# A change to a kernel

A Trainium2 kernel in Tile for eight cores. Each change is traced through the code before it is run; then its result is given, and at the end why.

## The inputs

From the reference program:

~~~python
D_MODEL = 1024
BATCH = 1
SEQ = 512
DEPTH = 1
GLA_HEADS = 4
GLA_DK = 128
GLA_DV = 256
GLA_RANK = 16
GLA_TAU = 16.0
GLA_CHUNK = 64
MOBA_HEADS = 8
MOBA_DH = 64
MOBA_BLOCK = 256
MOBA_TOPK = 3
MOBA_Q_CHUNK = 16
REL_BUCKETS = 32
REL_MAX_DIST = 128
D_FF = 2816
CONV_W = 3
EPS = 1e-6
N_BRANCHES = 2
NEG_INF = -1e30
GLA_QK_W = GLA_HEADS * GLA_DK
GLA_V_W = GLA_HEADS * GLA_DV
MOBA_W = MOBA_HEADS * MOBA_DH
IN_SPLITS = (GLA_QK_W, GLA_QK_W, GLA_V_W, GLA_V_W, GLA_RANK, MOBA_W, MOBA_W, MOBA_W, N_BRANCHES * D_MODEL)
D_IN = 2 * GLA_QK_W + 2 * GLA_V_W + GLA_RANK + 3 * MOBA_W + N_BRANCHES * D_MODEL
kernel_name = 'gla_moba_gated_hybrid'
_drawn_inputs = setup_float32
def setup_float32(seed: int = 0) -> dict:
    key = jax.random.key(0)
    ks = jax.random.split(key, 16)
    def nrm(k, shape, scale):
        return jax.random.normal(k, shape, jnp.float32) * scale
    return {
        'x': nrm(ks[0], (BATCH, SEQ, D_MODEL), 1.0),
        'rel_bias': nrm(ks[1], (REL_BUCKETS, MOBA_HEADS), 0.5),
        'norm_mix': 1.0 + nrm(ks[2], (DEPTH, D_MODEL), 0.05),
        'w_in': nrm(ks[3], (DEPTH, D_MODEL, D_IN), D_MODEL ** -0.5),
        'w_lr_up': nrm(ks[4], (DEPTH, GLA_RANK, GLA_QK_W), GLA_RANK ** -0.5),
        'b_forget': 1.0 + nrm(ks[5], (DEPTH, GLA_QK_W), 0.5),
        'gla_out_norm': 1.0 + nrm(ks[6], (DEPTH, GLA_V_W), 0.05),
        'w_branch_gla': nrm(ks[7], (DEPTH, GLA_V_W, D_MODEL), GLA_V_W ** -0.5),
        'w_branch_moba': nrm(ks[8], (DEPTH, MOBA_W, D_MODEL), MOBA_W ** -0.5),
        'w_out': nrm(ks[9], (DEPTH, D_MODEL, D_MODEL), D_MODEL ** -0.5),
        'norm_ffn': 1.0 + nrm(ks[10], (DEPTH, D_MODEL), 0.05),
        'w_up': nrm(ks[11], (DEPTH, D_MODEL, 2 * D_FF), D_MODEL ** -0.5),
        'conv_w': nrm(ks[12], (DEPTH, CONV_W, 2 * D_FF), CONV_W ** -0.5),
        'conv_b': nrm(ks[13], (DEPTH, 2 * D_FF), 0.02),
        'w_down': nrm(ks[14], (DEPTH, D_FF, D_MODEL), D_FF ** -0.5),
        'norm_final': 1.0 + nrm(ks[15], (D_MODEL,), 0.05),
    }
def setup_float32(seed=0):
    import zlib
    import numpy as np
    out = dict(_drawn_inputs(seed))
    spreads = {}
    factors = {'gla_out_norm': 3.16, 'conv_b': 4.025}
    for name, (base, spread) in spreads.items():
        noise = np.random.default_rng([zlib.crc32(name.encode()), seed]).standard_normal(out[name].shape)
        drawn = base * np.exp(spread * noise) if base else spread * noise
        out[name] = jnp.asarray(drawn.astype(out[name].dtype))
    for name, factor in factors.items():
        out[name] = (out[name] * factor).astype(out[name].dtype)
    return out
def setup_inputs():
    return {k: jnp.asarray(v).astype(jnp.bfloat16) for k, v in setup_float32(0).items()}
~~~

## The kernel

This version passes the check below.

~~~python
import numpy as np
import ml_dtypes
import concourse.bass as bass
from concourse import mybir
BF = mybir.dt.bfloat16
F32 = mybir.dt.float32
ACT = mybir.ActivationFunctionType
OP = mybir.AluOpType
AX = mybir.AxisListType
CHIP = ("core_a", "core_b", "hbm")
GROUP = [list(range(8))]
D = 1024
T = 512
FF = 352
DFF = 2816
EPS = 1e-6
O_Q, O_K, O_V, O_R, O_A, O_QB, O_KB, O_VB, O_G = 0, 512, 1024, 2048, 3072, 3088, 3600, 4112, 4624
FCH = ((0, 128), (128, 128), (256, 96))
def input_shard_spec():
    return {
        "rel_bias": (None, CHIP),
        "w_lr_up": (None, None, ("core_a", "core_b")),
        "b_forget": (None, ("core_a", "core_b")),
        "gla_out_norm": (None, CHIP),
        "norm_final": ("hbm",),
        "w_down": (None, None, "hbm"),
    }
def _bucket(d):
    n = np.maximum(d, 0)
    nf = np.maximum(n, 1).astype(np.float32)
    large = 16 + (np.log(nf / np.float32(16)) / np.float32(np.log(8.0)) * 16).astype(np.int32)
    return np.where(n < 16, n, np.minimum(large, 31))
def _tables():
    p = np.arange(128)
    ident = np.eye(128, dtype=np.float32)
    anti = ident[::-1].copy()
    mask = ((p[:, None] <= p[None, :]) & (p[:, None] // 64 == p[None, :] // 64)).astype(np.float32)
    a = np.concatenate([ident, anti, mask], axis=1)
    hot = np.zeros((33, 640), np.float32)
    u = np.arange(640)
    dist = 511 - u
    b = _bucket(dist)
    for i in range(640):
        hot[b[i] if dist[i] >= 0 else 32, i] = 1.0
    return a.astype(ml_dtypes.bfloat16), hot.astype(ml_dtypes.bfloat16)
def kernel(tc, ins, outs):
    nc = tc.nc
    out = outs[0]
    x, w_in = ins["x"], ins["w_in"]
    ca, chot = _tables()
    t_a = nc.inline_tensor(ca, name="cst_a")
    t_h = nc.inline_tensor(chot, name="cst_hot")
    SYNC = mybir.DependencyInfo(mybir.DependencyClass.Sync, mybir.DependencyReason.DATA)
    NOSYNC = mybir.DependencyInfo(mybir.DependencyClass.NoSync, mybir.DependencyReason.DATA)
    def after(i, j, info=None):
        tc.add_manual_dep(i.ins, j.ins.name, info or SYNC, reason="order")
    with (
        tc.sbuf_pool(name="sb", bufs=1) as sb,
        tc.psum_pool(name="pg", bufs=4) as pg,
        tc.psum_pool(name="pm", bufs=4) as pm,
        tc.tile_pool(name="dr", bufs=1, space=bass.MemoryType.DRAM) as dr,
    ):
        def G(shape, dt=F32):
            return pg.tile(shape, dt, name="g")
        def M(shape, dt=F32):
            return pm.tile(shape, dt, name="m")
        def S(shape, dt, name, tag=None):
            return sb.tile(shape, dt, name=name, tag=tag or name)
        def table(name, prev):
            p = nc.scalar.preload_act_table_set(name)
            after(p, prev, NOSYNC)
            return p
        hot = S([33, 640], BF, "hot")
        relb = S([33, 1], BF, "relb")
        nc.vector.memset(relb[:], -1e30)
        xt = S([128, 4, D], BF, "xt")
        for t in range(4):
            nc.sync.dma_start(out=xt[:, t, :], in_=x[0, t * 128:(t + 1) * 128, :])
        cst = S([128, 3, 128], BF, "cst")
        nc.scalar.dma_start(out=cst[:], in_=t_a[:, :].rearrange("p (a b) -> p a b", a=3))
        nc.sync.dma_start(out=hot[:], in_=t_h[:, :])
        nc.gpsimd.dma_start(out=relb[0:32, :], in_=ins["rel_bias"][:, :])
        ident, anti, mask = (cst[:, i, :] for i in range(3))
        vr = S([18, 128], BF, "vr")
        vdma = nc.scalar.dma_start(out=vr[0:8, :], in_=ins["norm_mix"][0].rearrange("(a b) -> a b", b=128))
        nc.gpsimd.dma_start(out=vr[8:16, :], in_=ins["norm_ffn"][0].rearrange("(a b) -> a b", b=128))
        nc.gpsimd.dma_start(out=vr[16:17, :], in_=ins["b_forget"][:, :])
        nc.gpsimd.dma_start(out=vr[17:18, :], in_=ins["gla_out_norm"][:, :])
        wlr = S([128, 128], BF, "wlr")
        nc.vector.memset(wlr[:], 0.0)
        for q in range(4):
            nc.gpsimd.dma_start(out=wlr[32 * q:32 * q + 16, :], in_=ins["w_lr_up"][0])
        pid = nc.sync.partition_id()
        half = nc.sync.snap(pid // 2)
        apid = nc.scalar.partition_id()
        agrp = nc.scalar.snap(apid // 2 * 2)
        ahh = nc.scalar.snap(apid % 2)
        wv = w_in[0].rearrange("(k p) n -> p k n", p=128)
        chain, gate = [], []
        def bulk(dst, src):
            i = nc.sync.dma_start(out=dst, in_=src)
            if gate:
                after(i, gate[-1])
            if len(chain) > 2:
                after(i, chain[-3])
            chain.append(i)
        def wslice(name, off, w):
            t = S([128, 8, w], BF, name)
            bulk(t[:], wv[:, :, bass.ds(off, w)])
            return t
        wA = S([128, 8, 32], BF, "wA")
        nc.vector.memset(wA[:], 0.0)
        bulk(wA[:, :, 0:16], wv[:, :, O_A:O_A + 16])
        wK = wslice("wK", half * 128 + O_K, 128)
        wB = S([128, 8, 128], BF, "wB")
        bulk(wB[:, :, 0:64], wv[:, :, bass.ds(pid * 64 + O_QB, 64)])
        bulk(wB[:, :, 64:128], wv[:, :, bass.ds(pid * 64 + O_KB, 64)])
        wQ = wslice("wQ", half * 128 + O_Q, 128)
        wV = S([128, 8, 192], BF, "wV")
        bulk(wV[:, :, 0:128], wv[:, :, bass.ds(pid * 128 + O_V, 128)])
        bulk(wV[:, :, 128:192], wv[:, :, bass.ds(pid * 64 + O_VB, 64)])
        wR = wslice("wR", pid * 128 + O_R, 128)
        xo = S([64, D], BF, "xo")
        wG = wslice("wG", pid * 256 + O_G, 256)
        bulk(xo[:], x[0, bass.ds(pid * 64, 64), :])
        Wb = S([64, 8, D], BF, "Wb")
        vb = ins["w_branch_moba"][0].rearrange("(r p) n -> p r n", p=64)
        for i in range(2):
            bulk(Wb[:, 4 * i:4 * i + 4, :], vb[:, 4 * i:4 * i + 4, :])
        Wa = S([128, 8, D], BF, "Wa")
        Wo = S([128, 8, D], BF, "Wo")
        va, vo = (ins[n][0].rearrange("(k p) n -> p k n", p=128) for n in ("w_branch_gla", "w_out"))
        def load_wo(i):
            bulk(Wo[:, 2 * i:2 * i + 2, :], vo[:, 2 * i:2 * i + 2, :])
        for i in range(4):
            bulk(Wa[:, 2 * i:2 * i + 2, :], va[:, 2 * i:2 * i + 2, :])
        load_wo(0)
        load_wo(1)
        cw = S([8, FF], BF, "cw")
        for ab in range(2):
            nc.sync.dma_start(out=cw[ab * 4:ab * 4 + 3, :], in_=ins["conv_w"][0, :, bass.ds(pid * FF + ab * DFF, FF)])
            nc.sync.dma_start(out=cw[ab * 4 + 3:ab * 4 + 4, :], in_=ins["conv_b"][:, bass.ds(pid * FF + ab * DFF, FF)])
        gfin = S([128, 512], BF, "gfin")
        nc.sync.dma_start(out=gfin[:], in_=ins["norm_final"][:].unsqueeze(0).broadcast_to([128, 512]))
        Wu = S([128, 8, 2 * FF], BF, "Wu")
        vu = ins["w_up"][0].rearrange("(k p) n -> p k n", p=128)
        Wd = S([128, 3, 8, 512], BF, "Wd")
        vd = ins["w_down"][0].rearrange("(r f) n -> f r n", f=FF)
        def load_wu():
            for i in range(2):
                for ab in range(2):
                    bulk(Wu[:, 4 * i:4 * i + 4, ab * FF:(ab + 1) * FF],
                         vu[:, 4 * i:4 * i + 4, bass.ds(pid * FF + ab * DFF, FF)])
        def load_wd(j):
            f0, m = FCH[j]
            for i in range(2):
                bulk(Wd[0:m, j, 4 * i:4 * i + 4, :], vd[f0:f0 + m, 4 * i:4 * i + 4, :])
        zt = S([128, 512], BF, "zt")
        nc.vector.memset(zt[:], 0.0)
        eps = S([128, 1], F32, "eps")
        nc.vector.memset(eps[:], EPS)
        c80 = S([128, 1], F32, "c80")
        nc.vector.memset(c80[:], 80.0)
        onec = S([128, 1], F32, "onec")
        nc.vector.memset(onec[:], 1.0)
        ones256 = S([128, 128], BF, "ones256")
        nc.vector.memset(ones256[:], 1.0 / 256)
        ones1 = S([128, 128], BF, "ones1")
        nc.vector.memset(ones1[:], 1.0)
        smask = S([128, 8, 64], F32, "smask")
        nc.gpsimd.memset(smask[:], 1.0)
        nc.gpsimd.memset(smask[:, :, 0:1], 0.0)
        def warm(pool, n, dep=None):
            w = pool([128, 512])
            for q in range(n):
                i = nc.tensor.matmul(w[:], zt[:, 0:128], zt[:], start=True, stop=True)
                if dep is not None and q == 0:
                    after(i, dep, NOSYNC)
        x1s = S([64, 8, 64], BF, "x1s")
        x1r = S([64, 8, 64], BF, "x1r")
        xrs = S([128, 8, 64], BF, "xrs")
        xrr = S([128, 8, 64], BF, "xrr")
        xgs = S([128, 8, 2, 64], BF, "xgs")
        xgr = S([128, 8, 2, 64], BF, "xgr")
        x3s = S([128, 8, 64], BF, "x3s")
        x3r = S([128, 8, 64], BF, "x3r")
        x2b = S([128, 8, 64], BF, "x2b")
        hr = S([128, 2, 8, 4, 64], BF, "hr")
        r2s = S([128, 64], BF, "r2s")
        rr2 = S([128, 8, 64], BF, "rr2")
        gss = [S([m, 8, 128], BF, f"gs{j}", tag=("wG", "wV", "wK")[j]) for j, (_, m) in enumerate(FCH)]
        grs = [S([m, 8, 128], BF, f"gr{j}") for j, (_, m) in enumerate(FCH)]
        ys = S([128, 512], BF, "ys")
        yss = S([128, 2], F32, "yss")
        ysr = S([128, 8, 2], F32, "ysr")
        yr = S([128, 8, 512], BF, "yr")
        ET = mybir.EngineType
        HAND = {ET.PE, ET.Activation, ET.DVE}
        hand = tc.manual_schedule(engines=HAND)
        hand.__enter__()
        after(nc.scalar.preload_act_table_set("natural_log_exp_and_others"), vdma, NOSYNC)
        bvec = S([1, 640], BF, "bvec")
        pbs = []
        ss = S([128, 8], F32, "ss")
        rs = S([128, 4], F32, "rs")
        junkv = S([128, D], BF, "junkv")
        junk = S([128, D], BF, "junk")
        hT = S([128, 8, T], BF, "hT")
        pt = [M([128, 2, T], BF) for _ in range(4)]
        def sqa(t, lo, hi, col):
            nc.scalar.activation(junk[:, lo:hi], xt[:, t, lo:hi], ACT.Square, accum_out=ss[:, col:col + 1])
        def sqv(t, lo, hi, col):
            nc.vector.scalar_tensor_tensor(out=junkv[:, lo:hi], in0=xt[:, t, lo:hi], scalar=1.0, in1=xt[:, t, lo:hi],
                                           op0=OP.mult, op1=OP.mult, accum_out=ss[:, col:col + 1])
        def rstd(t):
            nc.scalar.activation(rs[:, t:t + 1], ss[:, t:t + 1], ACT.Ln, bias=eps[:], scale=1.0 / D)
            nc.scalar.activation(rs[:, t:t + 1], rs[:, t:t + 1], ACT.Exp, scale=-0.5)
        def norm(t):
            nc.vector.tensor_scalar(out=xt[:, t, :], in0=xt[:, t, :], scalar1=rs[:, t:t + 1], scalar2=None, op0=OP.mult)
            for k in range(8):
                nc.tensor.transpose(pt[k // 2][:, k % 2, t * 128:(t + 1) * 128], xt[:, t, k * 128:(k + 1) * 128], ident)
        sqa(0, 0, D, 0)
        rstd(0)
        sqv(1, 0, D, 1)
        pv = G([128, 18], BF)
        vec = S([128, 18], F32, "vec")
        nc.tensor.transpose(pv[:], vr[:], ident[0:18, 0:18])
        norm(0)
        sqa(2, 0, D, 2)
        rstd(1)
        rstd(2)
        norm(1)
        sqv(3, 512, D, 4)
        sqa(3, 0, 512, 3)
        norm(2)
        nc.vector.tensor_tensor(out=ss[:, 3:4], in0=ss[:, 3:4], in1=ss[:, 4:5], op=OP.add)
        warm(G, 2)
        rstd(3)
        nc.vector.tensor_copy(out=vec[:], in_=pv[:])
        gmix, gffn, bfg, gno = vec[:, 0:8], vec[:, 8:16], vec[:, 16:17], vec[:, 17:18]
        norm(3)
        warm(G, 2)
        pA, pK = G([128, T]), M([128, T])
        def mm(p, w, k, m=128):
            nc.tensor.matmul(p[0:m, :], w[:, k, 0:m], hT[:, k, :], start=(k == 0), stop=(k == 7))
        for k in range(8):
            if k in (1, 3, 5):
                nc.scalar.activation(hT[:, k, :], pt[k // 2][:, k % 2, :], ACT.Copy, scale=gmix[:, k:k + 1])
            else:
                nc.vector.tensor_scalar(out=hT[:, k, :], in0=pt[k // 2][:, k % 2, :], scalar1=gmix[:, k:k + 1],
                                        scalar2=None, op0=OP.mult)
        for rd in range(2):
            for q in range(4):
                k = 4 * rd + q
                nc.tensor.matmul(pA[32 * q:32 * q + 32, :], wA[:, k, :], hT[:, k, :], start=(rd == 0), stop=(rd == 1))
            for k in range(4 * rd, 4 * rd + 4):
                mm(pK, wK, k)
        alr = S([128, T], BF, "alr")
        nc.scalar.copy(out=alr[:], in_=pA[:])
        for o, w in ((0, 512), (512, 128)):
            pbs.append(G([1, w]))
            nc.tensor.matmul(pbs[-1][:], relb[:], hot[:, o:o + w], start=True, stop=True)
            nc.vector.tensor_copy(out=bvec[:, o:o + w], in_=pbs[-1][:])
        bd = dr.tile([1, 640], BF, name="bd")
        nc.gpsimd.dma_start(out=bd[:], in_=bvec[:])
        Bt = S([128, 512], BF, "Bt")
        bap = bd[:]
        nc.gpsimd.dma_start(out=Bt[:], in_=bass.AP(bap.tensor, bap.offset, [[1, 128], [1, 512]]))
        pz = G([128, T])
        nc.tensor.matmul(pz[:], wlr[:], alr[:], start=True, stop=True)
        pQB = M([128, T])
        for k in range(8):
            mm(pQB, wB, k)
        z1 = S([128, T], F32, "z1")
        nc.scalar.activation(z1[:], pz[:], ACT.Abs, bias=bfg)
        z4 = S([128, T], F32, "z4")
        nc.vector.tensor_scalar(out=z4[:], in0=pz[:], scalar1=bfg, scalar2=0.0, op0=OP.add, op1=OP.min)
        nc.scalar.activation(z1[:], z1[:], ACT.Exp, scale=-1.0)
        nc.scalar.activation(z1[:], z1[:], ACT.Ln, bias=onec[:])
        qb = S([64, T], BF, "qb")
        nc.vector.tensor_tensor(out=z4[:], in0=z4[:], in1=z1[:], op=OP.subtract)
        cb = S([128, T], F32, "cb")
        nc.vector.tensor_tensor_scan(out=cb[:], data0=smask[:].rearrange("p a b -> p (a b)"), data1=z4[:],
                                     initial=0.0, op0=OP.mult, op1=OP.add)
        nc.scalar.activation(qb[:], pQB[0:64, :], ACT.Copy, scale=0.125)
        kb = S([64, T], BF, "kb")
        nc.scalar.copy(out=kb[:], in_=pQB[64:128, :])
        pQ = G([128, T])
        for k in range(8):
            mm(pQ, wQ, k)
        vv = S([128, 4, 192], BF, "vv")
        pvs = []
        for t2 in range(2):
            p = M([128, 2, 192])
            for tt in range(2):
                t = t2 * 2 + tt
                for k in range(8):
                    nc.tensor.matmul(p[:, tt, :], hT[:, k, t * 128:(t + 1) * 128], wV[:, k, :], start=(k == 0), stop=(k == 7))
            if t2 == 1:
                enb = S([128, T], F32, "enb")
                nc.scalar.activation(enb[:], cb[:], ACT.Exp, scale=-1.0 / 16)
                eb = S([128, T], F32, "eb")
                nc.scalar.activation(eb[:], cb[:], ACT.Exp, scale=1.0 / 16)
                eb3 = eb[:].rearrange("p (c i) -> p c i", i=64)
            pvs.append(p)
        for t2 in range(2):
            nc.scalar.copy(out=vv[:, t2 * 2:t2 * 2 + 2, :], in_=pvs[t2][:])
        kd = S([128, T], BF, "kd")
        nc.vector.tensor_tensor(out=kd[:], in0=pK[:], in1=enb[:], op=OP.mult)
        ke = S([128, 8, 64], BF, "ke")
        nc.vector.tensor_tensor(out=ke[:], in0=kd[:].rearrange("p (c i) -> p c i", i=64),
                                in1=eb3[:, :, 63:64].broadcast_to([128, 8, 64]), op=OP.mult)
        qd = S([128, T], BF, "qd")
        nc.vector.scalar_tensor_tensor(out=qd[:], in0=pQ[:], scalar=128.0 ** -0.5, in1=eb[:], op0=OP.mult, op1=OP.mult)
        with tc.collective(replica_groups=GROUP, sems=12,
                           shared_outs=[x1r[:], xrr[:], xgr[:], x3r[:], hr[:], rr2[:], grs[0][:], grs[1][:], grs[2][:], yr[:], ysr[:]]) as cc:
            def a2a(i, dst, src, pat="R p S f -> S p R f"):
                inc = cc.remote_dma_broadcast_einops(dst, src, remote_sem=cc.sems[i], rearrange=pat)
                cc.wait_inc(cc.sems[i], inc, acquire=[dst])
            def ag(i, dst, src, pat):
                inc = cc.remote_dma_broadcast_einops(dst, src, remote_sem=cc.sems[i], repeat=pat)
                cc.wait_inc(cc.sems[i], inc, acquire=[dst])
            pk = G([128, 4, 128], BF)
            for t in range(4):
                nc.tensor.transpose(pk[:, t, :], ke[:].rearrange("p c i -> p (c i)")[:, t * 128:(t + 1) * 128], ident)
            ket = S([128, 4, 128], BF, "ket")
            nc.scalar.copy(out=ket[:], in_=pk[:])
            pat = G([128, 4, 128])
            for t in range(4):
                nc.tensor.matmul(pat[:, t, :], kd[:, t * 128:(t + 1) * 128], qd[:, t * 128:(t + 1) * 128], start=True, stop=True)
            at = S([128, 4, 128], BF, "at")
            nc.vector.scalar_tensor_tensor(out=at[:], in0=pat[:], scalar=3e38, in1=mask.unsqueeze(1).broadcast_to([128, 4, 128]),
                                           op0=OP.min, op1=OP.mult)
            nmx = S([128, 4], F32, "nmx")
            sm = S([128, 4], F32, "sm")
            rsm = S([128, 4], F32, "rsm")
            P = [S([128, 128 * (i + 1)], BF, f"P{i}") for i in range(4)]
            PT = [S([128, 128 * (i + 1)], BF, f"PT{i}") for i in range(4)]
            pS = [None] * 4
            def scores(i):
                n = 128 * (i + 1)
                pS[i] = M([128, T])
                nc.tensor.matmul(pS[i][:, 0:n], qb[:, i * 128:(i + 1) * 128], kb[:, 0:n], start=True, stop=False)
                nc.tensor.matmul(pS[i][:, 0:n], anti, Bt[:, 512 - n:512], start=False, stop=True)
            def smax(i):
                n = 128 * (i + 1)
                nc.vector.tensor_reduce(out=nmx[:, i:i + 1], in_=pS[i][:, 0:n], axis=AX.X, op=OP.max, negate=True)
                return nc.scalar.activation(P[i][:], pS[i][:, 0:n], ACT.Exp, bias=nmx[:, i:i + 1], accum_out=sm[:, i:i + 1])
            def pnorm(i):
                nc.vector.reciprocal(out=rsm[:, i:i + 1], in_=sm[:, i:i + 1])
                nc.vector.tensor_scalar(out=P[i][:], in0=P[i][:], scalar1=rsm[:, i:i + 1], scalar2=None, op0=OP.mult)
            pU = [G([128, 4, 128]) for _ in range(2)]
            scores(0)
            scores(1)
            for t in range(4):
                for par in range(2):
                    b = par * 64
                    nc.tensor.matmul(pU[par][:, t, :], ket[b:b + 64, t, :], vv[b:b + 64, t, 0:128], start=True, stop=True,
                                     tile_position=(b, 0))
            St = S([128, 8, 128], BF, "St", tag="wQ")
            def state(c):
                nc.vector.scalar_tensor_tensor(out=St[:, c + 1, :], in0=St[:, c, :], scalar=eb[:, c * 64 + 63:c * 64 + 64],
                                               in1=pU[c % 2][:, c // 2, :], op0=OP.mult, op1=OP.add)
            pOa = G([128, T])
            pR = G([128, T])
            for k in range(8):
                mm(pR, wR, k)
            rr = S([128, T], F32, "rr", tag="enb")
            nc.scalar.activation(rr[:], pR[:], ACT.Relu, bias=c80[:])
            nc.scalar.activation(rr[:], rr[:], ACT.Exp, scale=-1.0, bias=c80[:])
            nc.scalar.activation(rr[:], rr[:], ACT.Ln, bias=onec[:])
            nc.scalar.activation(rr[:], rr[:], ACT.Exp, scale=-1.0)
            nc.vector.tensor_copy(out=St[:, 1, :], in_=pU[0][:, 0, :])
            for c in range(1, 7):
                state(c)
            for t in range(4):
                nc.tensor.matmul(pOa[:, t * 128:(t + 1) * 128], vv[:, t, 0:128], at[:, t, :], start=True, stop=False)
                for par in range(2):
                    c = 2 * t + par
                    if c:
                        nc.tensor.matmul(pOa[:, c * 64:(c + 1) * 64], St[:, c, :], qd[:, c * 64:(c + 1) * 64],
                                         start=False, stop=(par == 1))
            scores(2)
            scores(3)
            smax(0)
            smax(1)
            nc.vector.tensor_copy(out=x3s[:], in_=pOa[:].rearrange("p (s f) -> p s f", f=64))
            a2a(2, x3r[:], x3s[:])
            smax(2)
            nc.vector.scalar_tensor_tensor(out=xrs[:], in0=pR[:].rearrange("p (s f) -> p s f", f=64), scalar=gno,
                                           in1=rr[:].rearrange("p (s f) -> p s f", f=64), op0=OP.mult, op1=OP.mult)
            a2a(1, xrr[:], xrs[:])
            gate.append(cc.last_trigger)
            load_wo(2)
            load_wo(3)
            smax(3)
            for i in range(4):
                pnorm(i)
            pG = [M([128, T]), G([128, T])]
            def gate_mm(j, ks):
                for k in ks:
                    nc.tensor.matmul(pG[j][:], wG[:, k, j * 128:(j + 1) * 128], hT[:, k, :], start=(k == 0), stop=(k == 7))
            pO = M([128, T])
            pTa, pTb = M([128, 768], BF), M([128, T], BF)
            pT = [pTa[:, 0:128], pTa[:, 128:384], pTa[:, 384:768], pTb[:]]
            def ptr(i):
                for kc in range(i + 1):
                    nc.tensor.transpose(pT[i][:, kc * 128:(kc + 1) * 128], P[i][:, kc * 128:(kc + 1) * 128], ident)
                nc.vector.tensor_copy(out=PT[i][:], in_=pT[i])
            def pvm(i):
                for kc in range(i + 1):
                    nc.tensor.matmul(pO[0:64, i * 128:(i + 1) * 128], vv[:, kc, 128:192], PT[i][:, kc * 128:(kc + 1) * 128],
                                     start=(kc == 0), stop=(kc == i))
            gate_mm(0, range(8))
            gate_mm(1, range(4))
            for i in range(3):
                ptr(i)
            osq = S([128, 8, 64], BF, "osq", tag="z4")
            nc.scalar.activation(osq[:], x3r[:], ACT.Square)
            pms = G([128, 4, 64])
            o4 = osq[:].rearrange("p (h two) f -> p h two f", two=2)
            nc.tensor.matmul(pms[:], ones256[:], o4[:, :, 0, :], start=True, stop=False)
            nc.tensor.matmul(pms[:], ones256[:], o4[:, :, 1, :], start=False, stop=True)
            ptr(3)
            for i in range(4):
                pvm(i)
            gate_mm(1, range(4, 8))
            rms = S([128, 4, 64], F32, "rms")
            nc.scalar.activation(rms[:], pms[:], ACT.Ln, bias=eps[:])
            rmb = S([128, 4, 64], BF, "rmb")
            nc.scalar.activation(rmb[:], rms[:], ACT.Exp, scale=-0.5)
            nc.scalar.preload_act_table_set("silu_and_others")
            orr = S([128, 8, 64], BF, "orr")
            nc.vector.tensor_tensor(out=orr[:], in0=x3r[:], in1=xrr[:], op=OP.mult)
            oa = S([128, 8, 64], BF, "oa")
            for par in range(2):
                nc.vector.tensor_tensor(out=oa[:].rearrange("p (h two) f -> p h two f", two=2)[:, :, par, :],
                                        in0=orr[:].rearrange("p (h two) f -> p h two f", two=2)[:, :, par, :],
                                        in1=rmb[:], op=OP.mult)
            nc.vector.tensor_copy(out=x1s[:], in_=pO[0:64, :].rearrange("p (s f) -> p s f", f=64))
            a2a(0, x1r[:], x1s[:])
            for j in range(2):
                nc.scalar.activation(xgs[:, :, j, :], pG[j][:].rearrange("p (s f) -> p s f", f=64), ACT.Tanh, scale=0.5)
            a2a(3, xgr[:], xgs[:], "R p S j f -> S p R j f")
            gate.append(cc.last_trigger)
            load_wu()
            gh = S([128, 16, 64], BF, "gh", tag="wR")
            tA = S([128, 8, 64], BF, "tA")
            tB = S([128, 8, 64], BF, "tB")
            mx = S([128, 8, 64], BF, "mx")
            pAo = [G([128, 4, 64]) for _ in range(2)]
            for hh in range(2):
                for m in range(4):
                    for r in range(8):
                        nc.tensor.matmul(pAo[hh][:, m, :], Wa[:, r, (4 * hh + m) * 128:(4 * hh + m + 1) * 128], oa[:, r, :],
                                         start=(r == 0), stop=(r == 7))
            pB = G([128, 8, 64])
            for m in range(8):
                for r in range(8):
                    nc.tensor.matmul(pB[:, m, :], Wb[:, r, m * 128:(m + 1) * 128], x1r[:, r, :], start=(r == 0), stop=(r == 7))
            nc.vector.tensor_scalar(out=gh[:], in0=xgr[:].rearrange("p r j f -> p (r j) f"), scalar1=0.5, scalar2=0.5,
                                    op0=OP.mult, op1=OP.add)
            for hh in range(2):
                sl = slice(4 * hh, 4 * hh + 4)
                nc.vector.tensor_tensor(out=tA[:, sl, :], in0=gh[:, sl, :], in1=pAo[hh][:], op=OP.mult)
            for hh in range(2):
                sl = slice(4 * hh, 4 * hh + 4)
                nc.vector.tensor_tensor(out=tB[:, sl, :], in0=gh[:, 8 + 4 * hh:12 + 4 * hh, :], in1=pB[:, sl, :], op=OP.mult)
                nc.vector.tensor_tensor(out=mx[:, sl, :], in0=tA[:, sl, :], in1=tB[:, sl, :], op=OP.add)
            pX = [G([128, 4, 64]) for _ in range(2)]
            for h in range(2):
                nc.tensor.matmul(pX[h][:].rearrange("p m f -> p (m f)"), zt[:, 0:128], zt[:, 0:256], start=True, stop=False)
                for m in range(4):
                    nc.tensor.matmul(pX[h][:, m, :], xo[:, (4 * h + m) * 128:(4 * h + m + 1) * 128], ident[0:64, 0:64],
                                     start=False, stop=False)
            for kh in range(2):
                for m in range(8):
                    for k in range(4 * kh, 4 * kh + 4):
                        lm = nc.tensor.matmul(pX[m // 4][:, m % 4, :], Wo[:, k, m * 128:(m + 1) * 128], mx[:, k, :], start=False,
                                              stop=(m % 4 == 3 and k == 7))
            nc.scalar.preload_act_table_set("natural_log_exp_and_others")
            xsq = S([128, 8, 64], BF, "xsq")
            for hh in range(2):
                sl = slice(4 * hh, 4 * hh + 4)
                nc.vector.tensor_copy(out=x2b[:, sl, :], in_=pX[hh][:])
                xq = nc.scalar.activation(xsq[:, sl, :], x2b[:, sl, :], ACT.Square)
                ag(4 + hh, hr[:, hh], x2b[:, sl, :], "R p k f -> S p R k f")
            pm2 = G([128, 64])
            for k in range(8):
                nc.tensor.matmul(pm2[:], ones1[:], xsq[:, k, :], start=(k == 0), stop=(k == 7))
            r2 = S([128, 64], F32, "r2")
            nc.scalar.activation(r2[:], pm2[:], ACT.Ln, bias=eps[:], scale=1.0 / D)
            re = nc.scalar.activation(r2s[:], r2[:], ACT.Exp, scale=-0.5)
            ag(6, rr2[:], r2s[:], "R p f -> S p R f")
            gate.append(cc.last_trigger)
            for j in range(3):
                load_wd(j)
            rrf = rr2[:].rearrange("p r f -> p (r f)")
            for k in range(8):
                nc.vector.tensor_scalar(out=Wu[:, k, :], in0=Wu[:, k, :], scalar1=gffn[:, k:k + 1], scalar2=None, op0=OP.mult)
            tl = nc.scalar.preload_act_table_set("silu_and_others")
            pcv = G([128, 3, 8], BF)
            for j, (f0, m) in enumerate(FCH):
                nc.tensor.transpose(pcv[0:m, j, :], cw[:, f0:f0 + m], ident[0:8, 0:8])
            cv = S([128, 3, 8], F32, "cv")
            nc.vector.tensor_copy(out=cv[:, 0:2, :], in_=pcv[:, 0:2, :])
            nc.vector.tensor_copy(out=cv[0:96, 2, :], in_=pcv[0:96, 2, :])
            warm(M, 5, lm)
            hq = S([128, 8, 512], BF, "hq", tag="hT")
            hk = [hr[:, k // 4, :, k % 4, :] for k in range(8)]
            x2p = S([128, 4, 2, 64], BF, "x2p", tag="kb")
            xc = nc.scalar.copy(out=x2p[:].rearrange("p q r f -> p r q f"),
                                in_=hr[:, bass.ds(ahh, 1), bass.ds(agrp, 2), :, :].rearrange("p a r q f -> p (a r) q f"))
            after(xc, tl, NOSYNC)
            def up(j, ab, p, ks=range(8), lo=0, hi=T):
                f0, m = FCH[j]
                for k in ks:
                    w = Wu[:, k, ab * FF + f0:ab * FF + f0 + m]
                    if j == 0:
                        nc.tensor.matmul(p[0:m, :], w, hk[k], start=(k == 0), stop=(k == 7))
                    else:
                        nc.tensor.matmul(p[0:m, 0:hi - lo], w, hq[:, k, lo:hi], start=(k == 0), stop=(k == 7))
            def coef(j, ab, i):
                return cv[0:FCH[j][1], j, ab * 4 + i:ab * 4 + i + 1]
            def conv2(j, ab, p, u, lo=0, hi=T, o=0):
                m = FCH[j][1]
                nc.scalar.activation(u[0:m, lo:hi], p[0:m, lo - o:hi - o], ACT.Identity, bias=coef(j, ab, 3), scale=coef(j, ab, 2))
            def conv1(j, ab, p, u, ub, lo=0, hi=T, o=0):
                m = FCH[j][1]
                l1 = max(lo, 1)
                nc.vector.scalar_tensor_tensor(out=u[0:m, l1:hi], in0=p[0:m, l1 - 1 - o:hi - 1 - o], scalar=coef(j, ab, 1),
                                               in1=u[0:m, l1:hi], op0=OP.mult, op1=OP.add)
                if lo == 0:
                    nc.gpsimd.tensor_copy(out=ub[0:m, 0:2], in_=u[0:m, 0:2])
            def conv0(j, ab, p, u, ub, lo=0, hi=T, o=0):
                m = FCH[j][1]
                l2 = max(lo, 2)
                nc.vector.scalar_tensor_tensor(out=ub[0:m, l2:hi], in0=p[0:m, l2 - 2 - o:hi - 2 - o], scalar=coef(j, ab, 0),
                                               in1=u[0:m, l2:hi], op0=OP.mult, op1=OP.add)
            def silu(j, ub):
                sg = S([128, T], BF, f"sg{j}", tag=f"sg{j % 2}")
                m = FCH[j][1]
                nc.scalar.activation(sg[0:m, :], ub[0:m, :], ACT.Silu)
                return sg
            def prod(j, sg, ub, sl, dup):
                m = FCH[j][1]
                g4 = gss[j][:].rearrange("p (g h) f -> p g h f", h=2)
                s4 = sg[0:m, :].rearrange("p (s f) -> p s f", f=128)
                b4 = ub[0:m, :].rearrange("p (s f) -> p s f", f=128)
                n = sl.stop - sl.start
                if dup:
                    nc.vector.tensor_tensor(out=g4[:, sl], in0=s4[:, sl].unsqueeze(2).broadcast_to([m, n, 2, 128]),
                                            in1=b4[:, sl].unsqueeze(2).broadcast_to([m, n, 2, 128]), op=OP.mult)
                else:
                    nc.vector.tensor_tensor(out=g4[:, sl, 0, :], in0=s4[:, sl], in1=b4[:, sl], op=OP.mult)
                    nc.gpsimd.tensor_copy(out=g4[:, sl, 1, :], in_=g4[:, sl, 0, :])
            def utile(j, ab, tag):
                return (S([128, T], F32, f"u{j}{ab}", tag=tag), S([128, T], BF, f"ub{j}{ab}", tag=f"ub{j % 2}{ab}"))
            def scale_h(eng, k):
                eng.tensor_tensor(out=hq[:, k, :].rearrange("p (r f) -> p r f", f=64), in0=hk[k], in1=rr2[:], op=OP.mult)
            hand.__exit__(None, None, None)
            hand = tc.manual_schedule(engines=HAND | {ET.Pool})
            hand.__enter__()
            p0 = [M([128, T]) for _ in range(2)]
            up(0, 0, p0[0], range(4))
            up(0, 1, p0[1], range(2))
            up(0, 0, p0[0], range(4, 8))
            up(0, 1, p0[1], range(2, 8))
            v0 = S([128, T], BF, "v0", tag="z1")
            v1 = S([128, T], F32, "v1", tag="z4")
            for k in (5, 6, 7):
                scale_h(nc.gpsimd, k)
            for k in range(4):
                scale_h(nc.vector, k)
            nc.vector.tensor_tensor(out=v0[:], in0=p0[0][:], in1=rrf, op=OP.mult)
            scale_h(nc.vector, 4)
            ub00 = S([128, T], BF, "ub00")
            w1, w0 = S([128, T], BF, "w1", tag="cb"), S([128, T], BF, "w0", tag="eb")
            conv2(0, 0, v0, ub00)
            nc.scalar.activation(w1[:], v0[:], ACT.Copy, scale=coef(0, 0, 1))
            nc.scalar.activation(w0[:], v0[:], ACT.Copy, scale=coef(0, 0, 0))
            nc.vector.tensor_tensor(out=v1[:], in0=p0[1][:], in1=rrf, op=OP.mult)
            nc.vector.tensor_tensor(out=ub00[:, 1:T], in0=ub00[:, 1:T], in1=w1[:, 0:T - 1], op=OP.add)
            nc.vector.tensor_tensor(out=ub00[:, 2:T], in0=ub00[:, 2:T], in1=w0[:, 0:T - 2], op=OP.add)
            u01, ub01 = utile(0, 1, "junk")
            conv2(0, 1, v1, u01)
            sg0 = silu(0, ub00)
            conv1(0, 1, v1, u01, ub01)
            conv0(0, 1, v1, u01, ub01)
            prod(0, sg0, ub01, slice(0, 4), False)
            a2a(7, grs[0][:], gss[0][:])
            p1 = [M([128, T]) for _ in range(2)]
            up(1, 0, p1[0])
            up(1, 1, p1[1])
            u10, ub10 = utile(1, 0, "junkv")
            conv2(1, 0, p1[0], u10)
            conv1(1, 0, p1[0], u10, ub10)
            conv0(1, 0, p1[0], u10, ub10)
            u11, ub11 = utile(1, 1, "smask")
            conv2(1, 1, p1[1], u11)
            sg1 = silu(1, ub10)
            conv1(1, 1, p1[1], u11, ub11)
            conv0(1, 1, p1[1], u11, ub11)
            prod(1, sg1, ub11, slice(0, 4), False)
            a2a(8, grs[1][:], gss[1][:])
            p2 = [M([128, T]) for _ in range(3)]
            up(2, 0, p2[0])
            up(2, 1, p2[1], range(8), 0, T // 2)
            up(2, 1, p2[2], range(8), T // 2 - 2, T)
            u20, ub20 = utile(2, 0, "junk")
            u21, ub21 = utile(2, 1, "junkv")
            conv2(2, 0, p2[0], u20)
            conv1(2, 0, p2[0], u20, ub20)
            conv0(2, 0, p2[0], u20, ub20)
            conv2(2, 1, p2[1], u21, 0, T // 2)
            conv2(2, 1, p2[2], u21, T // 2, T, T // 2 - 2)
            sg2 = silu(2, ub20)
            for q, (lo, hi, o) in enumerate(((0, T // 2, 0), (T // 2, T, T // 2 - 2))):
                conv1(2, 1, p2[1 + q], u21, ub21, lo, hi, o)
                conv0(2, 1, p2[1 + q], u21, ub21, lo, hi, o)
                prod(2, sg2, ub21, slice(2 * q, 2 * q + 2), True)
            a2a(11, grs[2][:], gss[2][:])
            pY = [G([128, 256]) for _ in range(2)]
            for j in range(3):
                m = FCH[j][1]
                for c in range(2):
                    for r in range(8):
                        nc.tensor.matmul(pY[c][:], grs[j][:, r, :], Wd[0:m, j, r, c * 256:(c + 1) * 256],
                                         start=(j == 0 and r == 0), stop=(j == 2 and r == 7))
                    if j == 0:
                        for q in range(2):
                            nc.tensor.matmul(pY[c][:, q * 128:(q + 1) * 128], x2p[:, 2 * c + q].rearrange("p r f -> p (r f)"),
                                             ident, start=False, stop=False)
            ysq = S([128, 512], BF, "ysq", tag="xsq")
            for c in range(2):
                sl = slice(c * 256, (c + 1) * 256)
                (nc.vector.tensor_tensor(out=ys[:, sl], in0=pY[c][:], in1=gfin[:, sl], op=OP.mult))
                yq = nc.scalar.activation(ysq[:, sl], pY[c][:], ACT.Square, accum_out=yss[:, c:c + 1])
            ag(10, ysr[:], yss[:], "R p f -> S p R f")
            tl = table("natural_log_exp_and_others", yq)
            ag(9, yr[:], ys[:], "R p f -> S p R f")
            hand.__exit__(None, None, None)
        rf = S([128, 4], F32, "rf")
        nc.vector.tensor_reduce(out=rf[:], in_=ysr[:].rearrange("p (g h) o -> p g (h o)", h=2), op=OP.add, axis=AX.X)
        rfi = nc.scalar.activation(rf[:], rf[:], ACT.Ln, bias=eps[:], scale=1.0 / D)
        nc.scalar.activation(rf[:], rf[:], ACT.Exp, scale=-0.5)
        after(rfi, tl, NOSYNC)
        ot = S([128, 4, D], BF, "ot", tag="xt")
        for g in range(4):
            src = yr[:, 2 * g:2 * g + 2, 0:512]
            dst = ot[:, g, :].rearrange("p (h f) -> p h f", h=2)
            if g == 1:
                nc.scalar.activation(dst, src, ACT.Copy, scale=rf[:, g:g + 1])
            else:
                nc.vector.tensor_scalar(out=dst, in0=src, scalar1=rf[:, g:g + 1], scalar2=None, op0=OP.mult)
            (nc.sync, nc.scalar)[g % 2].dma_start(out=out[0, g * 128:(g + 1) * 128, :], in_=ot[:, g, :])
~~~

## The check

Each version is built for the chip and then run in the instruction-level simulator with its race detector on. The run must end, and the outputs must be finite and agree with the reference within bounds. A version can fail by a data race, a semaphore race, a deadlock, NaN or inf, wrong values, a read of memory that it has not written, or a refusal by the build. The simulator fills memory that was never written with NaN and refuses most reads of bytes that still belong to an earlier tile. Tile gives a tile its slot at its first write; tiles of one tag take their slots in the order in which the code first writes them, while other ready work may be reordered; a deadlock over slots is found when the kernel is built.

## Change 1, to the kernel above

~~~diff
--- before.py
+++ after.py
@@ -2,6 +2,7 @@
 import ml_dtypes
 import concourse.bass as bass
 from concourse import mybir
+from concourse.libnrt import PhysicalAddress, get_dma_mask_from_physical, logical_to_physical_core_id
 BF = mybir.dt.bfloat16
 F32 = mybir.dt.float32
 ACT = mybir.ActivationFunctionType
@@ -493,7 +494,7 @@
             re = nc.scalar.activation(r2s[:], r2[:], ACT.Exp, scale=-0.5)
             ag(6, rr2[:], r2s[:], "R p f -> S p R f")
             gate.append(cc.last_trigger)
-            for j in range(3):
+            for j in range(2):
                 load_wd(j)
             rrf = rr2[:].rearrange("p r f -> p (r f)")
             for k in range(8):
@@ -589,6 +590,8 @@
             conv0(0, 1, v1, u01, ub01)
             prod(0, sg0, ub01, slice(0, 4), False)
             a2a(7, grs[0][:], gss[0][:])
+            gate.append(cc.last_trigger)
+            load_wd(2)
             p1 = [M([128, T]) for _ in range(2)]
             up(1, 0, p1[0])
             up(1, 1, p1[1])
@@ -638,8 +641,16 @@
                 yq = nc.scalar.activation(ysq[:, sl], pY[c][:], ACT.Square, accum_out=yss[:, c:c + 1])
             ag(10, ysr[:], yss[:], "R p f -> S p R f")
             tl = table("natural_log_exp_and_others", yq)
-            ag(9, yr[:], ys[:], "R p f -> S p R f")
             hand.__exit__(None, None, None)
+            for arm in tc.SwitchCoreId([ET.Pool]):
+                node, rank = arm.node_id_4, arm.logical % 8
+                phys = [logical_to_physical_core_id(arm.logical - rank + r, node) for r in range(8)]
+                masks = [get_dma_mask_from_physical(p, phys[0]) for p in phys]
+                to = PhysicalAddress.from_phys(phys[0], node_id=node)
+                cc.remote_dma(yr[:, rank, :], ys[:], remote_sem=cc.sems[9], pid=to.pnc, routing_id=to.rid,
+                              dma_engine_mask=masks[rank])
+                if rank == 0:
+                    cc.wait_inc(cc.sems[9], sum(k.bit_count() for k in masks), acquire=[yr[:]])
         rf = S([128, 4], F32, "rf")
         nc.vector.tensor_reduce(out=rf[:], in_=ysr[:].rearrange("p (g h) o -> p g (h o)", h=2), op=OP.add, axis=AX.X)
         rfi = nc.scalar.activation(rf[:], rf[:], ACT.Ln, bias=eps[:], scale=1.0 / D)
~~~

### Trace

1. Hunks in order.
 - Import: adds `PhysicalAddress`, `get_dma_mask_from_physical`, `logical_to_physical_core_id`. No buffer.
 - `for j in range(3)` becomes `range(2)`: chunks 0 and 1 of `Wd` load behind the trigger of exchange 6.
 - After `a2a(7, ...)`: a new entry in `gate`, then `load_wd(2)`, touching `Wd[0:96, 2, :, :]` with two sync-queue DMAs.
 - Tail: `ag(9, yr[:], ys[:], ...)` goes, and with it its wait on `cc.sems[9]` on every core. After `hand.__exit__`, a `SwitchCoreId` over Pool sends `ys` into `yr[:, rank, :]` with `remote_dma`. Only the arm with `rank == 0` waits. Touched: `yr` [128, 8, 512], `ys` [128, 512], `cc.sems[9]`.

2. Does chunk 2 of `Wd` still get written before its read? `load_wd(2)` takes `f0, m = FCH[2] = (256, 96)`. For i=0 it writes `Wd[0:96, 2, 0:4, :]` and for i=1 `Wd[0:96, 2, 4:8, :]`. The reads are `Wd[0:m, j, r, c * 256:(c + 1) * 256]` with j=2, m=96, r=0..7. The writes precede them in program text and cover every element, so Tile orders the matmuls behind both DMAs. This closes.

3. Can the new gate form a cycle? `bulk` adds `after(i, gate[-1])`, now the trigger of exchange 7, and `after(i, chain[-3])`. The two new DMAs have as `chain[-3]` the last DMAs of `load_wd(1)`, which wait on the trigger of exchange 6. Exchange 7 sends `gss[0]`, produced from `Wu`, `hr`, `rr2` and `cv`; none of these needs `Wd[.., 2, ..]`. The first instruction needing that chunk is a down-projection matmul with j=2, which comes after exchange 11 in the text. The only later sync-queue work printed is the output stores, which need `yr` anyway. No wait points back. `Wd` has its own tag and one slot, so no slot release is involved. This closes.

4. Are the matmuls with j=0 and j=1 unaffected? `load_wd(0)` and `load_wd(1)` keep their partitions (128 and 128) and their gate. Yes. The accumulation group `start=(j == 0 and r == 0)`, `stop=(j == 2 and r == 7)` is unchanged.

5. The new send, arm by arm. `phys` is a list of eight physical ids in the group of the arm. For rank 0, `phys[0]` is that core itself, so it sends its own `ys` into its own `yr[:, 0, :]`. For rank 3, the source is core 3's `ys`, the destination core 0's `yr[:, 3, :]`. For rank 7, the destination is core 0's `yr[:, 7, :]`. The destination is `phys[0]` in all arms, since `to = PhysicalAddress.from_phys(phys[0], node_id=node)` and `pid=to.pnc, routing_id=to.rid`. Shapes: [128, 512] into [128, 512], both bf16 in SBUF, legal for a DMA. Eight disjoint slices together cover core 0's `yr`.

6. Is the count on core 0 right? Each sender uses `masks[rank]`, the mask from its own physical id to `phys[0]`. The wait is `sum(k.bit_count() for k in masks)`. If one increment arrives per engine of the mask, the eight sends give exactly this sum. The total can only be met when every sender has finished, because no other exchange uses `cc.sems[9]`: indices 0 to 8, 10 and 11 are the others. The increment rule of `remote_dma` is not in the printed lines. The Trainium skill's "DMA: Bandwidth & Descriptors" says that data has landed only at the full count, which the sum respects. No two increments can stand in for each other at the total. Nothing printed makes this a semaphore race.

7. Does `ys` reach the send complete? `ys[:, 0:256]` and `ys[:, 256:512]` are both written by `nc.vector.tensor_tensor(out=ys[:, sl], ...)` before the loop. The send reads all 512 columns, so the dependence holds for both halves. Nothing later writes `ys`, and its tag is unshared.

8. Does `hand.__exit__` before the switch break an order? It closes manual scheduling for PE, Activation, DVE and Pool before the switch. The preceding `ag(10, ...)` fills `ysr` on all cores and keeps its own wait. The read of `ysr` in `tensor_reduce` therefore has its data on every core. This closes.

9. Who writes `yr` on cores 1 to 7? Before the change, `ag(9, yr[:], ys[:], "R p f -> S p R f")` repeated each source over all receivers, so each core got eight slices and waited with `acquire=[dst]`. After the change the only writer of `yr` in the text is the `remote_dma` of step 5, and its target is core 0 in every arm. A search for another writer finds the allocation `yr = S([128, 8, 512], BF, "yr")`, the `shared_outs` entry, the `acquire` of the `wait_inc` in the arm for rank 0, and the tail read; none of these writes data. The tag is `yr` itself, so the slot holds no earlier tile.

10. Is the read of `yr` limited to core 0? The tail has no condition: `src = yr[:, 2 * g:2 * g + 2, 0:512]` for g=0..3, on every core. At g=0 core 1 runs `nc.vector.tensor_scalar(out=dst, in0=src, scalar1=rf[:, g:g + 1], ...)` on `yr[:, 0:2, :]`, which nobody wrote there. At g=1 the Activation copy reads `yr[:, 2:4, :]`; at g=3 `nc.vector.tensor_scalar` reads `yr[:, 6:8, :]`. All are unwritten on seven cores. Such SBUF holds NaN in the simulator. `rf` is finite, and NaN times a finite number is NaN.

11. Does the NaN reach an output? `dma_start(out=out[0, g * 128:(g + 1) * 128, :], in_=ot[:, g, :])` runs on all cores, so cores 1 to 7 store 512 x 1024 NaN values. Core 0 would store the right values. The printed code contains no declaration that restricts the output to one core: `input_shard_spec` covers inputs only. Whether the check examines the outputs of every core is not printed; a check of core 0 alone, with no inspection of intermediates, would let this pass.

12. Can Tile refuse it at build? All cores share one program; `yr` has a writer and, in the arm for rank 0, an `acquire`. The tile thus gets its slot and a recorded write, so the build has no evident ground to call it unwritten. The fault is per core and appears in the run.

13. Weighing. The moved `Wd` load is ordered and complete. The gather to core 0 is sound for core 0. The leading fault is certain on every schedule: seven cores multiply and store a `yr` that never received data. It can be named as a read of unwritten memory, but what the simulator holds there is NaN, which first meets the DVE scaling and then `out`. The forecast is NaN, with a real reserve for a check that takes only core 0's output.

Verdict before the run: it produces NaN or inf (chance of passing: 27 in 100).

### Result

The version read memory that it had not written, or went out of bounds.

~~~text
concourse.bass_interp.WorkerFailure: Worker process crashed during simulation: 2 (exit code 1), 3 (exit code 1), 4 (exit code 1), 6 (exit code 1), 7 (exit code 1), 8 (exit code 1)
Worker 2 raised RuntimeError: Attempt to read data for sbuf tensor yr_207 (id: 55) accessed memory that's uninitialized
(The other workers' errors are in this exception's `raised`, and on stderr.)
~~~

## Trying a fix

Steps 9 and 10 found it: `yr_207` is `yr`, and six workers, among them worker 2, are named as crashed; only worker 2's read is quoted. Because every core stores `out`, the repair keeps the addressed sends but directs them to all eight cores, with a wait in every arm.

~~~diff
--- before.py
+++ after.py
@@ -646,10 +646,10 @@
                 node, rank = arm.node_id_4, arm.logical % 8
                 phys = [logical_to_physical_core_id(arm.logical - rank + r, node) for r in range(8)]
-                masks = [get_dma_mask_from_physical(p, phys[0]) for p in phys]
-                to = PhysicalAddress.from_phys(phys[0], node_id=node)
-                cc.remote_dma(yr[:, rank, :], ys[:], remote_sem=cc.sems[9], pid=to.pnc, routing_id=to.rid,
-                              dma_engine_mask=masks[rank])
-                if rank == 0:
-                    cc.wait_inc(cc.sems[9], sum(k.bit_count() for k in masks), acquire=[yr[:]])
+                masks = [get_dma_mask_from_physical(p, phys[rank]) for p in phys]
+                for dest in phys:
+                    to = PhysicalAddress.from_phys(dest, node_id=node)
+                    cc.remote_dma(yr[:, rank, :], ys[:], remote_sem=cc.sems[9], pid=to.pnc, routing_id=to.rid,
+                                  dma_engine_mask=get_dma_mask_from_physical(phys[rank], dest))
+                cc.wait_inc(cc.sems[9], sum(k.bit_count() for k in masks), acquire=[yr[:]])
         rf = S([128, 4], F32, "rf")
         nc.vector.tensor_reduce(out=rf[:], in_=ysr[:].rearrange("p (g h) o -> p g (h o)", h=2), op=OP.add, axis=AX.X)
~~~

Each core now receives eight disjoint slices that fill its `yr`, and its tail waits for the sum of the eight incoming masks. The arms may announce different totals, which the join allows. The new risk is that `remote_dma` counts differently from one increment per engine of the mask, or that eight sends in an arm meet a rule of the collective that one send did not. The first risk was already in the failing version, hidden behind the unwritten read, so a pass is likely but not certain. Chance of passing: 68 in 100.

The patched version passed the check.

The pass confirms that filling `yr` on every core removes the refused read, and it supports the mask sum as the count; the patched version was not run on a chip. The patch cures the fault. It gives up the single destination: the arms of the eight cores now hold 64 sends in place of eight. Confining the tail to core 0 is another place to mend, but whether the check accepts that is untested. The moved `load_wd(2)` was not tested alone.

## Why change 1 failed

A send fills only the core that it addresses, and a tile that has a writer in the shared program can still be unwritten on another core. Before the change, `ag(9, yr[:], ys[:], "R p f -> S p R f")` protected the tail by delivering and awaiting all eight slices on every core.

In the form used here `wait_inc` executes nothing by itself, and the padding at the join adds counts, not data. That a read of such bytes is refused comes from the message.

On a chip (not run) the other cores would scale and store leftover bytes, and core 0 would be unaffected.

The trace in hindsight. The cause is right, but the predicted first symptom was not: the trace expected NaN to travel to `out`, and the simulator refused the read. Steps 9 and 10 decided it.

Step 13: "which first meets the DVE scaling and then `out`" is false; the message stops at the read, so the NaN stores of steps 11 and 13 never happen.

Step 3: "the last DMAs of `load_wd(1)`" is false. With two entries per call, `chain[-3]` is the second DMA of `load_wd(0)`, then the first of `load_wd(1)`. The conclusion stands.

Step 6 rested on the unprinted increment rule of `remote_dma`. The pass of the patched version supports its count. It leaves step 11's doubt open, since every core now stores a filled `out`. Six workers are listed, not seven; the message does not explain that.

To carry over. When a gather to all cores is replaced by sends to fewer cores, check every later read of the destination that the cores left out still run, where an announced or padded wait brings no data.
